# A change to a kernel

A Trainium2 kernel in Tile. Each change is traced through the code before it is run; then its result is given, and at the end why.

## The inputs

From the reference program:

~~~python
D_MODEL = 2048
BATCH = 1
SEQ = 256
DEPTH = 1
CTX_LEN = 256
GRID_W = 64
EPS = 1e-6
N_MOD = 6
CONV_DIM = 2048
CONV_WIDTH = 31
DN_HEADS = 16
DN_DK = 128
DN_DV = 128
DN_QK = DN_HEADS * DN_DK
DN_V = DN_HEADS * DN_DV
SHORT_CONV = 5
CHUNK = 64
PEER_HEADS = 8
PEER_KEYS = 128
PEER_EXPERTS = PEER_KEYS * PEER_KEYS
PEER_QDIM = 256
PEER_HALF = PEER_QDIM // 2
PEER_TOPK = 16
PEER_BLOCK = 128
COL_GLU = 2 * CONV_DIM
COL_QKV = 2 * DN_QK + DN_V
COL_Z = DN_V
COL_AB = 4 * DN_HEADS
COL_BR = 2 * D_MODEL
IN_COLS = COL_GLU + COL_QKV + COL_Z + COL_AB + COL_BR
kernel_name = 'hybrid_conv_gdn_peer_prefix_dit'
_drawn_inputs = setup_inputs
def setup_inputs(seed: int = 0) -> dict:
    key = jax.random.key(seed)
    ks = jax.random.split(key, 28)
    f32 = jnp.float32
    D = D_MODEL
    def nrm(k, shape, scale):
        return jax.random.normal(k, shape, f32) * scale
    dt = jnp.exp(jax.random.uniform(ks[14], (DEPTH, 2, DN_HEADS), f32,
                                    float(np.log(1e-3)), float(np.log(1e-1))))
    return {
        'x': nrm(ks[0], (BATCH, SEQ, D), 1.0),
        'c': nrm(ks[1], (BATCH, D), 1.0),
        'ctx': nrm(ks[2], (BATCH, CTX_LEN, D), 1.0),
        'c_ctx': nrm(ks[3], (D,), 1.0),
        'w_mod': nrm(ks[4], (DEPTH, D, N_MOD * D), 0.5 * D ** -0.5),
        'b_mod': nrm(ks[5], (DEPTH, N_MOD * D), 0.02),
        'norm1_g': 1.0 + nrm(ks[6], (DEPTH, D), 0.05),
        'norm2_g': 1.0 + nrm(ks[7], (DEPTH, D), 0.05),
        'w_in': nrm(ks[8], (DEPTH, D, IN_COLS), D ** -0.5),
        'conv_w': nrm(ks[9], (DEPTH, CONV_WIDTH, CONV_DIM), CONV_WIDTH ** -0.5),
        'conv_b': nrm(ks[10], (DEPTH, CONV_DIM), 0.02),
        'conv_ln_g': 1.0 + nrm(ks[11], (DEPTH, CONV_DIM), 0.05),
        'conv_ln_b': nrm(ks[12], (DEPTH, CONV_DIM), 0.02),
        'w_conv_out': nrm(ks[13], (DEPTH, CONV_DIM, D), CONV_DIM ** -0.5),
        'dn_short_w': nrm(ks[15], (DEPTH, SHORT_CONV, COL_QKV), SHORT_CONV ** -0.5),
        'dn_a_log': jnp.log(jax.random.uniform(ks[16], (DEPTH, 2, DN_HEADS), f32, 1.0, 16.0)),
        'dn_dt_bias': dt + jnp.log(-jnp.expm1(-dt)),
        'dn_norm_g': 1.0 + nrm(ks[17], (DEPTH, DN_DV), 0.05),
        'w_dn_out': nrm(ks[18], (DEPTH, DN_V, D), DN_V ** -0.5),
        'w_out': nrm(ks[19], (DEPTH, D, D), D ** -0.5),
        'peer_w_q': nrm(ks[20], (DEPTH, D, PEER_HEADS * PEER_QDIM), D ** -0.5),
        'peer_key1': nrm(ks[21], (DEPTH, PEER_HEADS, PEER_KEYS, PEER_HALF), PEER_HALF ** -0.5),
        'peer_key2': nrm(ks[22], (DEPTH, PEER_HEADS, PEER_KEYS, PEER_HALF), PEER_HALF ** -0.5),
        'peer_u': nrm(ks[23], (DEPTH, PEER_EXPERTS, D), D ** -0.5),
        'peer_v': nrm(ks[24], (DEPTH, PEER_EXPERTS, D), PEER_HEADS ** -0.5),
        'final_g': 1.0 + nrm(ks[25], (D,), 0.05),
    }
def setup_inputs(seed=0):
    import zlib
    import numpy as np
    out = dict(_drawn_inputs(seed))
    spreads = {}
    factors = {'ctx': 3.62,
     'c_ctx': 5.771,
     'b_mod': 3.448,
     'norm1_g': 4.549,
     'norm2_g': 15.256,
     'conv_b': 37.259,
     'conv_ln_g': 40.247,
     'conv_ln_b': 64.0,
     'dn_norm_g': 7.417}
    for name, (base, spread) in spreads.items():
        noise = np.random.default_rng([zlib.crc32(name.encode()), seed]).standard_normal(out[name].shape)
        drawn = base * np.exp(spread * noise) if base else spread * noise
        out[name] = jnp.asarray(drawn.astype(out[name].dtype))
    for name, factor in factors.items():
        out[name] = (out[name] * factor).astype(out[name].dtype)
    return out
~~~

## The kernel

This version passes the check below. Parts that the changes do not touch are left out, as marked.

~~~python
import heapq
import itertools
from contextlib import ExitStack
import numpy as np
import concourse.bass as bass
import concourse.tile as tile
from concourse import mybir
from concourse._compat import with_exitstack
F32 = mybir.dt.float32
F32R = mybir.dt.float32r
F16 = mybir.dt.float16
I32 = mybir.dt.int32
U32 = mybir.dt.uint32
U16 = mybir.dt.uint16
AF = mybir.ActivationFunctionType
ALU = mybir.AluOpType
AX = mybir.AxisListType
PSUM = bass.MemoryType.PSUM
DRAM = bass.MemoryType.DRAM
P = 128
D = 2048
T = 256
NCH = D // P
H = 16
PH = 8
NK = 128
TOPK = 16
EPS = 1e-6
GRID_W = 64
ROWS = T // GRID_W
CW = 31
GRP = 8
NGRP = NK // GRP
LAG = 6
RAW = 4
LOOK = {"a0": 0, "a1": 1, "a": 2, "b": 3, "b2": 3, "b3": 3, "u": 3, "c": 3}
SPLIT = {"a0": "P", "a1": "VP", "a": "P", "b": "PPPV", "b2": "PV", "b3": "PPPPV", "u": "PVP", "c": "VVVP"}
GLU_A = 8
Z_AT = (1, 4)
GAP = dict(N=1, C0=3, C=3, P0=1, Pv=3, Pk=4, Pq=3, Pn=2, PG=3, PA=3, PD=3, Pat=2, Pkh=2, Pkl=1,
           L0=4, LX=4, LY=4, F0=5, FX=5, FY=5, FZ=2, IT=4, E=4, Z1=5, Z2=5,
           Sv=2, Sr=4, Sn=4, SS=4, So=3, Ss=1, Sf=1, Sa=2, Sg=5, So2=3,
           M=11.5, M0=1.75, MT=3, V=1.75, VS=3, LN=1.5, NW=1, W=7, D=24, RT=4, RC=6, RB=7, H0=32, HP=12, G0=4)
C_ID, C_ONE, C_IO, C_TF, C_TB, C_SF, C_SB, C_BD, C_IC = 0, 128, 256, 384, 512, 640, 768, 896, 1024
C_LC = 1056
C_LF = C_LC + 2 * 5 * 32
C_END = C_LF + 2 * 2 * 128
QTR = 512
M_LAG = 5
MODS = [(v, at, QTR) for at in range(0, 2048, QTR) for v in (1, 0)]
MODS_2 = [(v, at, 1024) for v in (2, 4, 3, 5) for at in (0, 1024)]
Q_BM, Q_N1, Q_N2, Q_CB, Q_LG, Q_LB, Q_FG, Q_GN = 0, 96, 112, 128, 144, 160, 176, 192
Q_SW = 193
Q_C = Q_SW + 48 * 5
Q_AL = Q_C + 32
Q_DT = Q_AL + 32
Q_CW = Q_DT + 32
Q_END = Q_CW + NCH * CW
def constants():
    i = np.arange(P)
    r, c = i[:, None], i[None, :]
# ... lines 62 to 70 left out
    for s in range(7):
        low = ((r >> (s + 1)) == (c >> (s + 1))) & (((r >> s) & 1) == 1) & (((c >> s) & 1) == 0)
        for d, m in enumerate((low, low.T)):
            if s < 5:
                for b in range(4):
                    at = C_LC + (d * 5 + s) * 32
                    f[32 * b:32 * b + 32, at:at + 32] = m[32 * b:32 * b + 32, 32 * b:32 * b + 32]
            else:
                at = C_LF + (d * 2 + s - 5) * P
                f[:, at:at + P] = m
    f[:, C_IO:C_IO + P] = c
    return f
TAGS_A = {
# ... lines 84 to 88 left out
ALIAS_A = {"sq": "De", "ms": "Gs", "rs": "Zf", "acc": "Lg", "abT": "Lg", "g5": "S", "ab": "kts", "al": "vts", "js": "jp", "ht": "at", "row": "De", "ua": "zt", "ut": "zt"}
TAGS_B = {"sm": (1024, 12), "oh": (512, 8), "row": (2048, 1), "slots": (3072, 1), "cw": (2048, 1)}
def tagged(pool, shape, dt, name, tag, tags):
    n = {F32: 4, F32R: 4, F16: 2, U32: 4}[dt]
    for d in shape[1:]:
        n *= d
    assert n <= tags[tag][0], (name, tag, n)
    return pool.tile(shape, dt, name=name, tag=tag, bufs=tags[tag][1])
def chk(t):
    return t.rearrange("p (c t) -> p c t", t=P)
def bc(ap, axis, shape):
    return ap.unsqueeze(axis).to_broadcast(shape)
@with_exitstack
def body(ctx: ExitStack, tc: tile.TileContext, a: dict, out: bass.AP, dbg=None):
    nc = tc.nc
    dbg = dbg or {}
    cst = ctx.enter_context(tc.tile_pool(name="cst", bufs=1))
    strm = ctx.enter_context(tc.tile_pool(name="strm", bufs=2))
    big = ctx.enter_context(tc.tile_pool(name="big", bufs=8))
    dram = ctx.enter_context(tc.tile_pool(name="dram", bufs=1, space=DRAM))
    god = dram.tile([P, H, T], F32, name="god")
    def unit(name, dt=F32, pool=None):
        return (pool or big).tile([P, 8, T], dt, name=name, tag="u8")
    cur = {"phase": "a"}
    raws, parts, made = [], [], [0, 0]
    todo, serial, now = [], itertools.count(), [0]
    def raw_load(src, name="raw"):
        raw = strm.tile([P, 1024], F32, name=name, tag="raw", bufs=RAW)
        if len(src.shape) == 3:
            raw = raw.rearrange("p (j n) -> p j n", j=src.shape[1])
        nc.sync.dma_start(raw, src)
        return raw
    def source(key):
        if key[0] == "peer_v":
            n = key[2]
            return [a["peer_v"][key[1], n // 2][:, 1024 * (n % 2):1024 * (n % 2) + 1024]]
        return [a[key[0]][key[1]][:, 1024 * u:1024 * u + 1024] for u in range(2)]
    nh = dbg.get("heads", H)
    heads = []
    for h in range(nh):
        heads += [64 + h] + ([78 + h] if h >= 2 else []) + [48 + h, 32 + h]
    order = list(heads)
    for n in range(NCH):
        order += [80 + nh - 2 + i for i, at in enumerate(Z_AT) if at == n] + [n, 16 + n]
    order = [("w_in", nt) for nt in order]
    for n in range(NCH):
        order += [("w_in", 112 + n), ("w_dn_out", n)]
    order += [("w_in", 96 + n) for n in range(NCH)]
    order += [(w, n) for w in ("w_conv_out", "w_out", "w_q") for n in range(NCH)]
    together = [[("w_in", 64), ("w_in", 48), ("w_in", 32)],
                [("w_conv_out", n) for n in range(2)], [("w_q", n) for n in range(2)]]
    order += [("peer_u", n) for n in range(LAG * GRP)]
    for g in range(NGRP):
        if 0 < g <= NGRP - LAG:
            order += [("peer_u", (g + LAG - 1) * GRP + n) for n in range(GRP)]
        order += [("peer_v", g, n) for n in range(NCH)]
    if dbg.get("stop") == 1:
        order = [("w_in", nt) for nt in heads + [78 + nh, 0, 1, 2, 3, 4, 79 + nh, 0, 1, 2, 3, 4]]
    srcs = []
    for key in order:
        group = [t for t in together if key in t]
        if not group:
            srcs += [(key, src) for src in source(key)]
        elif key == group[0][0]:
            srcs += [(k, source(k)[u]) for u in range(2) for k in group[0]]
    def load():
        while len(raws) < LOOK[cur["phase"]] and made[0] < len(srcs):
            key, src = srcs[made[0]]
            raws.append((key, raw_load(src)))
            made[0] += 1
    def prep():
        if not raws:
            return
        key, raw = raws.pop(0)
        hi = strm.tile([P, 1024], F32R, name="whi", tag="whi", bufs=3)
        lo = strm.tile([P, 1024], F32R, name="wlo", tag="wlo", bufs=3)
        nc.scalar.copy(hi, raw)
        order = SPLIT[cur["phase"]]
        eng = nc.gpsimd if order[made[1] % len(order)] == "P" else nc.vector
        made[1] += 1
        eng.tensor_tensor(lo, raw, hi.bitcast(F32), ALU.subtract)
        load()
        parts.append((key, hi.rearrange("p (c n) -> p c n", n=P), lo.rearrange("p (c n) -> p c n", n=P)))
    def mm3(ps, wh, wl, ah, al, start, stop):
        nc.tensor.matmul(ps, wh, ah, start=start, stop=False)
        nc.tensor.matmul(ps, wh, al, start=False, stop=False)
        nc.tensor.matmul(ps, wl, ah, start=False, stop=stop)
    def advance(t, g):
        wait = next(g, None)
        if wait is not None:
            heapq.heappush(todo, (t + wait, next(serial), g))
    def start(g):
        advance(now[0], g)
    def step():
        t, _, g = heapq.heappop(todo)
        now[0] = max(now[0], t)
        advance(t, g)
    def drain():
        while todo:
            step()
    def tick():
        now[0] += 1
        while todo and todo[0][0] <= now[0]:
            step()
    def products(keys, acts, sink, first):
        pss = [[cur["psg"].tile([P, T], F32, name="ps_p", tag="g") for _ in acts] for _ in keys]
        halves = 1 if keys[0][0] == "peer_v" else 2
        for u in range(halves):
            ws = [parts.pop(0) for _ in keys]
            assert [w[0] for w in ws] == keys, (ws, keys)
            for c in range(8):
                for ps, (_, wh, wl) in zip(pss, ws):
                    for p_, (ah, al) in zip(ps, acts):
                        mm3(p_, wh[:, c, :], wl[:, c, :], ah[u][:, c, :], al[u][:, c, :],
                            u == 0 and c == 0, u == halves - 1 and c == 7)
                        tick()
            for _ in keys:
                prep()
        for k, ps in enumerate(pss):
            start(sink(first + k, ps))
    def product(key, acts, sink):
        products([key], acts, lambda _, ps: sink(ps), 0)
    def whole(g):
        while True:
            try:
                next(g)
            except StopIteration as e:
                return e.value
    pf = cst.tile([P, Q_CW], F32, name="pf")
    nc.scalar.dma_start(pf, a["params"][:, :Q_CW])
    cc = cst.tile([P, 3, P], F32, name="cc")
    nc.scalar.dma_start(cc, a["consts"][:, C_ID:C_ID + 3 * P].rearrange("p (a b) -> p a b", b=P))
    ident, ones, iota = cc[:, 0, :], cc[:, 1, :], cc[:, 2, :]
    modL = cst.tile([P, 6, NCH], F32, name="modL")
    modC = cst.tile([P, 2, NCH], F32, name="modC")
    def mod_stream(mods, depth):
        seq = [(v, at, w, r) for v, at, w in mods for r in range(0, D, P * 1024 // w)]
        tiles = []
        def following():
            if not seq and cur["phase"] == "a0":
                cur["phase"] = "a"
                load()
            while len(tiles) <= depth and seq:
                v, at, w, r = seq.pop(0)
                src = a["w_mod"][r:r + P * 1024 // w, v * D + at:v * D + at + w]
                tiles.append(raw_load(src.rearrange("(j p) n -> p j n", p=P)))
            return tiles.pop(0)
        return following
    def mod_part(v, at, w, sc, alloc, psum_tile, following, gap):
        n, tall, wide = w // 4, 1024 // w, w // 512
        ps = psum_tile("ps_mod")[:, :n]
        for c in range(0, NCH, tall):
            raw = following()
            for j in range(tall):
                for g in range(4):
                    nc.tensor.matmul(ps[32 * g:32 * g + 32, :], sc[:, c + j, :], raw[:, j, g * n:(g + 1) * n],
                                     start=(c + j == 0), stop=(c + j == NCH - 1), tile_position=(0, 32 * g))
            yield gap
        row = alloc([P, T], tag="row", name="modrow")[:, :n]
        nc.vector.tensor_copy(row, ps)
        yield GAP['MT']
        tr = psum_tile("ps_modt")[:, :n].rearrange("p (j n) -> p j n", j=wide)
        for j in range(wide):
            nc.tensor.transpose(tr[:, j, :], row[:, j * P:(j + 1) * P], ident)
        cols = tr.rearrange("p j (g r) -> p g j r", r=32)
        q, qn = at // P, w // P
        for r, dst in ((0, modL), (1, modC)):
            if r == 0 or v < 2:
                nc.vector.tensor_tensor(dst[:, v, q:q + qn].rearrange("p (g j) -> p g j", j=wide), cols[:, :, :, r],
                                        pf[:, Q_BM + v * NCH + q:Q_BM + v * NCH + q + qn].rearrange(
                                            "p (g j) -> p g j", j=wide), ALU.add)
        yield GAP['MT']
    def newton_steps(x, shape, gap, tag="sm"):
        y, t = cur["work"](shape, tag=tag, name="rsy"), cur["work"](shape, tag=tag, name="rst")
        nc.vector.tensor_scalar(y.bitcast(I32), x.bitcast(I32), -0.5, 1597463007.0, ALU.mult, ALU.add)
        yield gap
        for _ in range(3):
            nc.vector.tensor_tensor(t, y, y, ALU.mult)
            yield gap
            nc.vector.scalar_tensor_tensor(t, t, -0.5, x, ALU.mult, ALU.mult)
            yield gap
            nc.vector.scalar_tensor_tensor(y, t, 1.5, y, ALU.add, ALU.mult)
            yield gap
        return y
    def inverse_rms(acc):
        work, bank = cur["work"], cur["bank"]
        pt = bank("ps_tok")
        for k in range(2):
            nc.tensor.matmul(pt[:, k:k + 1], acc[:, k * P:(k + 1) * P], ones[:, 0:1], start=True, stop=True)
        ms = work([P, 2], tag="ms")
        nc.vector.tensor_scalar(ms, pt[:, 0:2], 1.0 / D, EPS, ALU.mult, ALU.add)
# ... lines 280 to 282 left out
        for k in range(2):
            nc.vector.tensor_scalar(dg[:, k, :], ident, y[:, k:k + 1], None, ALU.mult)
            nc.tensor.matmul(ps[:, k * P:(k + 1) * P], ones, dg[:, k, :], start=True, stop=True)
        return ps
    if True:
        pa = ExitStack()
        wk = pa.enter_context(tc.tile_pool(name="wk", bufs=2))
        psg = pa.enter_context(tc.tile_pool(name="psg", bufs=3, space=PSUM))
        psd = pa.enter_context(tc.tile_pool(name="psd", bufs=5, space=PSUM))
        def work(shape, dt=F32, tag="f2", bufs=None, name=None):
            return tagged(wk, shape, dt, name or tag, ALIAS_A.get(tag, tag), TAGS_A)
        def bank(name, tag="d"):
            return psd.tile([P, 512], F32, name=name, tag=tag, bufs={"d": 2, "s": 1, "p": 1, "m": 1}[tag])
        cur.update(work=work, psg=psg)
        man = tc.manual_schedule()
        man.__enter__()
        swh = pf[:, Q_SW:Q_SW + 240].rearrange("p (a b) -> p a b", b=5)
        nc.vector.tensor_scalar(pf[:, Q_SW:Q_SW + 240], pf[:, Q_SW:Q_SW + 240], 0.5, None, ALU.mult)
        sc = cst.tile([P, NCH, 32], F32, name="sc")
# ... lines 302 to 310 left out
        for c in range(0, NCH, 2):
            for s, nm in enumerate(("ctxT", "xT")):
                tag = "kT" if c < 4 else "vT" if c < 6 else ("kk", "h2")[(c // 2 * 2 + s) % 2]
                t = work([P, 2, T], tag=tag, name=f"x_{s}")
                nc.scalar.dma_start(t, a[nm][:, c:c + 2, :])
                xs[s] += [t[:, 0, :], t[:, 1, :]]
        def mod_bank(name):
            return bank(name, "m")
        following = mod_stream(MODS, 3)
        def mean_squares():
            acc = work([P, 512], tag="acc")
            for c in range(NCH):
                sq = work([P, 2, T], tag="sq")
                for s in range(2):
                    nc.scalar.square(sq[:, s, :], xs[s][c])
                sq = sq.rearrange("p a b -> p (a b)")
                if c == 0:
                    first = sq
                else:
                    nc.vector.tensor_tensor(acc, first if c == 1 else acc, sq, ALU.add)
                yield 1
            ps_ss = bank("ps_ss", "s")
            nc.tensor.matmul(ps_ss, ones, acc, start=True, stop=True)
            ms = work([P, 512], tag="ms")
            nc.vector.tensor_scalar(ms, ps_ss, 1.0 / D, EPS, ALU.mult, ALU.add)
            yield 1
            r = yield from newton_steps(ms, [P, 512], 0, "rs")
            rstd.append(r.rearrange("p (s t) -> p s t", s=2))
        rstd = []
        gs = work([P, 2, NCH], tag="vn", name="gs")
        def scales(q):
            n = QTR // P
            for s, m in enumerate((modC, modL)):
                nc.vector.scalar_tensor_tensor(gs[:, s, n * q:n * q + n], m[:, 1, n * q:n * q + n], 1.0,
                                               pf[:, Q_N1 + n * q:Q_N1 + n * q + n], ALU.add, ALU.mult)
        def split_ab():
            wab = raw_load(a["w_ab"][:, :1024], "wab").rearrange("p (u c n) -> p u c n", u=2, n=64)
            yield
            for u in range(2):
                nc.scalar.copy(abh[u], wab[:, u])
                nc.vector.tensor_tensor(abl[u], wab[:, u], abh[u].bitcast(F32), ALU.subtract)
        abh = [work([P, 8, 64], F32R, tag="ab", name="abh") for _ in range(2)]
        abl = [work([P, 8, 64], F32R, tag="al", name="abl") for _ in range(2)]
        def first_weights():
            yield from split_ab()
            for _ in range(3):
                load()
                yield
                prep()
        cf = unit("cf").rearrange("p a b -> p (a b)")
        nc.scalar.dma_start(cf, a["consts"])
        squares = mean_squares()
        cur["phase"] = "a1"
        weights = first_weights()
        for i, part in enumerate(MODS[:2]):
            for c, _ in enumerate(mod_part(*part, sc, work, mod_bank, following, 0)):
                if c < 7:
                    next(squares, None)
                if c % 4 == 3:
                    next(squares, None)
                if i == 1:
                    next(weights, None)
        for _ in itertools.chain(squares, weights):
            pass
        cur["phase"] = "a0"
        scales(0)
        hh = [[unit(f"hh_{s}{u}", F32R) for u in range(2)] for s in range(2)]
        hl = [[unit(f"hl_{s}{u}", F32R) for u in range(2)] for s in range(2)]
        def normed(c):
            u = c // 8
            ts = [work([P, T], tag="ht") for _ in range(2)]
            for s in range(2):
                nc.vector.tensor_tensor(ts[s], xs[s][c], rstd[0][:, s, :], ALU.mult)
            for s, m in enumerate((modC, modL)):
                nc.vector.tensor_scalar(ts[s], ts[s], gs[:, s, c:c + 1], m[:, 0, c:c + 1], ALU.mult, ALU.add)
                nc.scalar.copy(hh[s][u][:, c % 8, :], ts[s])
            for s in range(2):
                nc.gpsimd.tensor_tensor(hl[s][u][:, c % 8, :], ts[s], hh[s][u][:, c % 8, :].bitcast(F32), ALU.subtract)
        for c in range(QTR // P):
            normed(c)
        csa = pa.enter_context(tc.tile_pool(name="csa", bufs=1))
        ct = csa.tile([P, 2, P], F32, name="ct")
        nc.vector.tensor_copy(ct.rearrange("p a b -> p (a b)"), cf[:, C_TF:C_TF + 2 * P])
        tri = [ct[:, 0, :], ct[:, 1, :]]
        st = csa.tile([P, 2, P], F32R, name="st")
        nc.vector.tensor_copy(st.rearrange("p a b -> p (a b)"), cf[:, C_SF:C_SF + 2 * P])
        c16 = csa.tile([P, 2 * P + 32], F16, name="c16")
        nc.vector.tensor_copy(c16[:, :P], cf[:, :P])
        nc.vector.tensor_copy(c16[:, P:], cf[:, C_BD:C_BD + P + 32])
        id16, bd16, ic16 = c16[:, :P], c16[:, P:2 * P], c16[:, 2 * P:]
        lv = csa.tile([P, C_END - C_LC], U16, name="lv")
        nc.vector.tensor_copy(lv, cf[:, C_LC:C_END])
        diag = csa.tile([P, P], U16, name="diag")
        nc.vector.tensor_copy(diag, cf[:, :P])
        far = csa.tile([P, 2, P], F16, name="far")
# ... lines 406 to 410 left out
        def mods_chain():
            for part in MODS[2:]:
                yield from mod_part(*part, sc, work, mod_bank, following, GAP['M0'])
                mods_done[0] += 1
        start(mods_chain())
        sh = [P, 4, 2, H]
        beta = csa.tile(sh, F32, name="beta")
        ghi = csa.tile(sh, F32R, name="ghi")
        glo = csa.tile(sh, F32R, name="glo")
        egs = csa.tile([P, 3, 2, 4, H], F32, name="egs")
        decayed = []
        def decays():
# ... lines 423 to 445 left out
            nc.vector.tensor_scalar(xb, xa, -1.0, None, ALU.mult)
            nc.vector.tensor_tensor(xb, xa, xb, ALU.min)
            nc.scalar.activation(e1, xb, AF.Exp)
            yield 3
# ... lines 450 to 457 left out
            nc.vector.tensor_tensor(l1, l1, e1, ALU.add)
            nc.vector.tensor_scalar(xa, xa, 0.0, None, ALU.max)
            nc.vector.tensor_tensor(l1, l1, xa, ALU.add)
            yield 2
# ... lines 462 to 468 left out
            for d in range(2):
                for k, m in enumerate((tri[d], st[:, d, :].bitcast(F32), ones)):
                    nc.tensor.matmul(ps_c[:, k, d], m, gg[:, :, d, :], start=True, stop=True)
            nc.scalar.activation(egs, ps_c[:, 0:3], AF.Exp)
            decayed.append(True)
            if "gg" in dbg:
                nc.sync.dma_start(dbg["gg"], gg.rearrange("p a b c -> p (a b c)"))
# ... lines 476 to 479 left out
        for i in range(2):
            pd = csa.tile([P, 2, T + 4], F32, name=f"pad{i}")
# ... lines 482 to 486 left out
        def short_conv(ps, blk, dst):
            n = len(ps)
            i_pad = n_pad[0] % 2
            n_pad[0] += 1
            while busy[i_pad]:
                yield 1
            busy[i_pad] = True
            pd = pads[i_pad]
            dst = dst.rearrange("p (s t) -> p s t", s=n)
# ... lines 496 to 508 left out
            def __init__(x, h):
                x.h, x.kT = h, None
        def in_k(x, ps):
            kT = work([P, 512], tag="kT")
            yield from short_conv(ps, 16 + x.h, kT)
            x.kT = kT
        def in_v(x, ps):
            vT = work([P, 512], tag="vT")
            yield from short_conv(ps, 32 + x.h, vT)
            x.vT = vT
        def in_q(x, ps):
            qT = work([P, T], tag="q")
            yield from short_conv(ps, x.h, qT)
            x.qT = qT
        def in_z(x, ps):
            x.zh = work([P, T], tag="z")
            zt = work([P, T], tag="zt")
            nc.scalar.activation(x.zh, ps[0], AF.Copy, scale=0.5)
            nc.scalar.activation(zt, x.zh, AF.Tanh)
            yield 2
            nc.vector.scalar_tensor_tensor(x.zh, zt, 1.0, x.zh, ALU.add, ALU.mult)
        def prepare(x):
            h, kT = x.h, x.kT
            def log_decays(d):
                lgs = []
                for g_ in (ghi, glo):
                    lg = work(B4, F32R, tag="Lg")
                    nc.gpsimd.tensor_tensor(lg, bc(tri[d], 1, B4), bc(g_[:, :, d, h].bitcast(F32), 2, B4), ALU.mult)
                    lgs.append(lg.rearrange("p a b -> p (a b)"))
                return lgs
# ... lines 539 to 573 left out
            for c in range(4):
                kc = kT[:, c * P:(c + 1) * P]
                nc.tensor.matmul(pg[:, c, :], kc, kc, start=True, stop=True)
            nc.vector.tensor_tensor(x.ng, egs[:, 0, :, :, h], x.nb, ALU.mult)
            nc.vector.tensor_tensor(x.ks, egs[:, 1, :, :, h], rk2, ALU.mult)
# ... lines 579 to 590 left out
            for d in range(2):
# ... lines 592 to 604 left out
                K = work(B4, tag="De")
# ... lines 606 to 613 left out
        def invert(x):
            def expand(t, name):
                o = work(B8, F16, tag="h2", name=name)
                nc.vector.tensor_tensor(o.rearrange("p c (b j) -> p c b j", j=32), bc(t, 2, [P, 8, 4, 32]),
                                        bc(bd16.rearrange("p (b j) -> p b j", j=32), 1, [P, 8, 4, 32]), ALU.mult)
                return o
            def expand_t(t):
                tt = work(C8, F16, tag="c8", name="Tt")
                nc.vector.transpose(tt.rearrange("p c j -> p (c j)"), t.rearrange("p c j -> p (c j)"))
                return expand(tt, "Z")
            def compact(name):
                return bank(name)[:, :T].rearrange("p (c j) -> p c j", j=32)
            def both(v):
                return v.rearrange("p (d c) j -> p d c j", d=2)
# ... lines 628 to 635 left out
            X = work(C8, F16, tag="c8", name="Xc")
            nc.vector.tensor_tensor(X, px, nbb, ALU.mult)
            nc.vector.copy_predicated(both(t), bc(lvc[:, :, 0, :], 2, D4), both(X))
            Z = expand_t(t)
            yield GAP['L0']
            for s in range(1, 5):
# ... lines 642 to 644 left out
                X = work(C8, F16, tag="c8", name="Xc")
# ... lines 646 to 651 left out
                if s < 4:
                    Z = expand_t(t)
                    yield GAP['LY']
            Tf = expand(t, "Tf")
            Z = expand_t(t)
            yield GAP['F0']
            half = [slice(0, 4), slice(4, 8)]
            def product(lhs, rhs, name):
                for d in range(2):
                    p_ = chk(bank(name))
                    for c in range(4):
                        m = 4 * d + c
                        nc.tensor.matmul(p_[:, c, :], lhs[:, m, :], id16 if rhs is None else rhs[:, m, :],
                                         start=True, stop=True)
                    yield half[d], d, p_
            for s in (5, 6):
                X = work(B8, F16, tag="h2", name="X")
# ... lines 669 to 674 left out
                Z = work(B8, F16, tag="h2", name="Z")
# ... lines 676 to 679 left out
            IT = work(B8, F16, tag="h2", name="IT")
            nc.vector.tensor_tensor(IT, bc(id16, 1, B8), Tf, ALU.subtract)
            E = work(B8, F16, tag="h2", name="E")
            yield GAP['IT']
            for d in range(2):
                pe = chk(bank("ps_E"))
                for c in range(4):
                    m = 4 * d + c
                    nc.tensor.matmul(pe[:, c, :], x.kh[:, m, :], Tf[:, m, :], start=True, stop=False)
                    nc.tensor.matmul(pe[:, c, :], x.kl[:, m, :], Tf[:, m, :], start=False, stop=True)
                for c in range(4):
                    m = 4 * d + c
# ... lines 692 to 704 left out
        def scan(x):
            h, kT, qT = x.h, x.kT, x.qT
            def sbank(name):
                return chk(bank(name, "s"))
            oacc = work([P, 2, P], tag="oacc")
            S = [None, None]
            order = ((0, 1, 2, 3), (1, 0, 3, 2))
            def scaled_v(n):
                vb = [work([P, P], tag="vb") for _ in range(2)]
                for d in range(2):
                    c = order[d][n]
                    nc.scalar.activation(vb[d], x.vts[:, c, :], AF.Copy, scale=beta[:, c, d, h:h + 1])
                return vb
            vb = scaled_v(0)
            yield GAP['Sv']
            for n in range(4):
                cs = [order[d][n] for d in range(2)]
                r = vb
                if n > 0:
                    pr = sbank("ps_kS")
                    for d, c in enumerate(cs):
                        nc.tensor.matmul(pr[:, d, :], kT[:, c * P:(c + 1) * P], S[d], start=True, stop=True)
                    r = [work([P, P], tag="r") for _ in range(2)]
                    for d, c in enumerate(cs):
# ... lines 729 to 736 left out
                for d, c in enumerate(cs):
                    nc.tensor.matmul(pn[:, d, :], x.Zf[d][:, c, :], r[d], start=True, stop=True)
                vn = work([P, 2, P], tag="vn")
                nc.scalar.copy(vn, pn[:, 0:2, :])
# ... lines 741 to 743 left out
                if n < 3:
                    pS = sbank("ps_S")
                    S2 = [work([P, P], tag="S") for _ in range(2)]
                    for d, c in enumerate(cs):
                        nc.tensor.matmul(pS[:, d, :], kd[:, d, :], vn[:, d, :], start=True, stop=True)
                    for d, c in enumerate(cs):
                        if n == 0:
                            nc.scalar.copy(S2[d], pS[:, d, :])
                        else:
                            nc.vector.scalar_tensor_tensor(S2[d], S[d], egs[:, 2, d, c, h:h + 1], pS[:, d, :],
                                                           ALU.mult, ALU.add)
                if n == 2:
                    yield GAP['So2']
                if n >= 2:
                    po = sbank("ps_o")
                    for d, c in enumerate(cs):
                        nc.tensor.matmul(po[:, 2 * d, :], qT[:, (c - 2) * P:(c - 1) * P], S[d], start=True, stop=True)
                        nc.tensor.matmul(po[:, 2 * d + 1, :], x.at[d][:, c - 2, :], vn[:, d, :], start=True, stop=True)
                    for d, c in enumerate(cs):
                        oa, eg = oacc[:, c - 2, :], egs[:, 0, d, c, h:h + 1]
                        if n == 2:
                            nc.scalar.copy(oa, po[:, 2 * d + 1, :])
                            nc.vector.scalar_tensor_tensor(oa, po[:, 2 * d, :], eg, oa, ALU.mult, ALU.add)
                        else:
                            nc.vector.scalar_tensor_tensor(oa, po[:, 2 * d, :], eg, oa, ALU.mult, ALU.add)
                            nc.vector.tensor_tensor(oa, po[:, 2 * d + 1, :], oa, ALU.add)
                if n < 3:
                    S = S2
# ... lines 772 to 793 left out
        WPAD = GRID_W + CW - 1
        up, up_done = [None] * NCH, [False] * NCH
        half_a = {}
        def glu_a(n, ps):
            if n % 5 == 0:
                t_ = unit(f"up_{n // 5}").rearrange("p a b -> p (a b)")
                nc.gpsimd.memset(t_, 0.0)
                for j in range(min(5, NCH - n)):
                    up[n + j] = t_[:, j * ROWS * WPAD:(j + 1) * ROWS * WPAD].rearrange("p (r w) -> p r w", r=ROWS)
            half_a[n] = cur["work"]([P, T], tag="ua")
            nc.scalar.activation(half_a[n], ps[0], AF.Copy, scale=0.5)
            yield 1
        def glu_b(n, ps):
            ut = cur["work"]([P, T], tag="ut")
            nc.scalar.activation(ut, ps[0], AF.Tanh, scale=0.5)
            yield 1
            nc.vector.scalar_tensor_tensor(up[n][:, :, 15:15 + GRID_W], ut.rearrange("p (r w) -> p r w", r=ROWS), 1.0,
                                           half_a[n].rearrange("p (r w) -> p r w", r=ROWS), ALU.add, ALU.mult)
            up_done[n] = True
        def glu(n):
            product(("w_in", n), [acts[1]], lambda ps: glu_a(n, ps))
            product(("w_in", 16 + n), [acts[1]], lambda ps: glu_b(n, ps))
# ... lines 816 to 818 left out
        def follow(x, ps):
            yield from in_q(x, ps)
            yield GAP['P0']
            while len(prepared) < x.h or x.kT is None or not decayed:
                yield 1
            if "mark" in dbg:
# ... lines 825 to 833 left out
        def mods_rest():
            following = mod_stream(MODS_2[:nh // 2], 1)
            for part in MODS_2[:nh // 2]:
                yield from mod_part(*part, sc, work, mod_bank, following, GAP['M'])
        first_jobs = [(("w_in", 64), (0, 1)), (("w_in", 48), (0, 1)), (("w_in", 32), (1,))]
        free = [psg.tile([P, T], F32, name="ps_p", tag="g") for _ in range(3)] + [bank("ps_p")[:, :T] for _ in range(2)]
        pss = [[free.pop(0) for _ in seqs] for _, seqs in first_jobs]
        ps_ab = [bank("ps_ab0", "s"), bank("ps_ab1", "p")]
        def first_products(q, which, ab):
            n = QTR // P
            for i in range(n):
                c = n * q + i
                if q and ab and i < n - 2:
                    normed(c + 2)
                u, e = c // 8, c % 8
                if ab:
                    for s in range(2):
                        mm3(ps_ab[s][:64, :T], abh[u][:, e, :], abl[u][:, e, :], hh[s][u][:, e, :], hl[s][u][:, e, :],
                            c == 0, c == NCH - 1)
                        tick()
                for j in which:
                    _, wh, wl = ws[j]
                    for p_, s in zip(pss[j], first_jobs[j][1]):
                        mm3(p_, wh[:, e, :], wl[:, e, :], hh[s][u][:, e, :], hl[s][u][:, e, :], c == 0, c == NCH - 1)
                        tick()
        n_q = D // QTR
        for q in range(n_q):
            while mods_done[0] < 2 * q + 2:
                step()
            if q:
                scales(q)
                for c in range(2):
                    normed(QTR // P * q + c)
            if q == n_q - 1:
                first_products(q - 1, [1, 2], False)
            if q % (n_q // 2) == 0:
                ws = [parts.pop(0) for _ in first_jobs]
                assert [w[0] for w in ws] == [j[0] for j in first_jobs]
            if q < n_q - 1:
                for _ in range(min(M_LAG, len(todo))):
                    step()
                first_products(q, range(3) if q < n_q - 2 else [0], True)
            if q == n_q // 2 - 1:
                cur["phase"] = "a1"
                load()
                for _ in first_jobs:
                    for _ in range(2):
                        if todo:
                            step()
                    prep()
                cur["phase"] = "a0"
        for j, what in enumerate((in_v, in_k, follow)):
            first_products(n_q - 1, [j], j == 0)
            prep()
            start(what(hd[0], pss[j]))
            if j == 0:
                start(decays())
        start(mods_rest())
        for h in range(1, nh):
            x = hd[h]
            product(("w_in", 64 + h), acts, lambda ps: in_v(x, ps))
            if h >= 2:
                z = hd[h - 2]
                product(("w_in", 78 + h), [acts[1]], lambda ps: in_z(z, ps))
            product(("w_in", 48 + h), acts, lambda ps: in_k(x, ps))
            product(("w_in", 32 + h), [acts[1]], lambda ps: follow(x, ps))
        if dbg.get("stop") == 1:
            for h in (nh - 2, nh - 1):
                product(("w_in", 80 + h), [acts[1]], lambda ps: in_z(hd[h], ps))
                for k in range(5):
                    product(("w_in", k), [acts[1]], lambda ps: iter(()))
            drain()
            man.__exit__(None, None, None)
            if "go" in dbg:
                for n in range(nh):
                    nc.sync.dma_start(dbg["go"][:, n], god[:, n, :])
# ... lines 910 to 922 left out
    with ExitStack() as pb:
        cur["phase"] = "b"
        big2 = pb.enter_context(tc.tile_pool(name="big2", bufs=7))
        wk = pb.enter_context(tc.tile_pool(name="wkb", bufs=2))
        psg = pb.enter_context(tc.tile_pool(name="psgb", bufs=3, space=PSUM))
        psd = pb.enter_context(tc.tile_pool(name="psdb", bufs=5, space=PSUM))
        def work(shape, dt=F32, tag="sm", bufs=None, name=None):
            return tagged(wk, shape, dt, name or tag, tag if tag in TAGS_B else "sm", TAGS_B)
        def bank(name, dt=F32):
            return psd.tile([P, 512], dt, name=name, tag="d")
        cur.update(work=work, psg=psg, bank=bank)
        def split(dh, dl, src):
            nc.scalar.copy(dh, src)
            nc.gpsimd.tensor_tensor(dl, src, dh.bitcast(F32), ALU.subtract)
        def add_up(acc, x, eng=nc.gpsimd):
            if acc[0] is None:
                acc[0] = x
            else:
                if acc[1] is None:
                    acc[1] = work([P, T], tag="acc")
                eng.tensor_tensor(acc[1], acc[0], x, ALU.add)
                acc[0] = acc[1]
        def total(acc, name):
            ps = bank(f"ps_{name}")[:, :T]
            nc.tensor.matmul(ps, ones, acc[1], start=True, stop=True)
            return ps
        def at(t, n):
            return t[n // 8][:, n % 8, :]
        gh = [unit(f"gh_{u}", F32R, big2) for u in range(2)]
        gl = [unit(f"gl_{u}", F32R, big2) for u in range(2)]
        def reload():
            tiles = []
            for n in range(NCH + 3):
                if n < NCH:
                    tiles.append(work([P, T], tag="go"))
                    nc.sync.dma_start(tiles[n], god[:, n, :])
                if n >= 3:
                    split(at(gh, n - 3), at(gl, n - 3), tiles[n - 3])
                yield GAP['G0']
        yd = [unit(f"yd_{u}", F32, big2) for u in range(2)]
        cv = [big2.tile([P, 8, T], F32, name=f"cv_{u}", tag="gx", bufs=2) for u in range(2)]
# ... lines 964 to 966 left out
        def gated(gate, ps_y, dst):
            yh = work([P, T], tag="yh")
            nc.scalar.activation(yh, ps_y, AF.Copy, scale=0.5)
            nc.vector.scalar_tensor_tensor(dst, gate, 1.0, yh, ALU.add, ALU.mult)
        conv_done, dn_done = [], []
        def convolution():
            acc = [None, None]
            for n in range(NCH):
                while not up_done[n]:
                    yield 4
                if n % 2 == 0:
# ... lines 978 to 982 left out
                for i in range(1, CW):
                    d_ = cvn[n].rearrange("p (r w) -> p r w", r=ROWS) if i == CW - 1 else pr
                    nc.vector.scalar_tensor_tensor(d_, up[n][:, :, i:i + GRID_W], cw[:, n, i:i + 1], pr, ALU.mult,
                                                   ALU.add)
                    yield GAP['V']
                add_up(acc, cvn[n])
            cur["phase"] = "b2"
            yield 14
            while len(dn_done) < NCH:
                yield 4
            ps_mu = total(acc, "mu")
# ... lines 994 to 1029 left out
        def br_dn(ps):
            gt = work([P, T], tag="gt")
            gates.append(gt)
            nc.scalar.activation(gt, ps[0], AF.Tanh, scale=0.5)
            yield 1
        def dn_out(n, ps):
            gated(gates[n], ps[0], at(yd, n))
            dn_done.append(n)
            yield 1
# ... lines 1039 to 1042 left out
        def br_conv(n, ps):
            nc.scalar.activation(at(gts, n), ps[0], AF.Tanh, scale=0.5)
            yield 1
# ... lines 1046 to 1048 left out
        def conv_out(n, ps):
            mg = work([P, T], tag="mg")
            gated(at(gts, n), ps[0], mg)
            yield 1
            nc.vector.tensor_tensor(mg, mg, at(yd, n), ALU.add)
            split(at(mh, n), at(ml, n), mg)
        if "mark" in dbg:
            print("MARK LN", now[0], len(conv_done))
        while len(conv_done) < 4:
            step()
        if "mark" in dbg:
            print("MARK LN", now[0], len(conv_done))
        mh = [unit(f"mh_{u}", F32R) for u in range(2)]
        ml = [unit(f"ml_{u}", F32R) for u in range(2)]
        products([("w_conv_out", n) for n in range(2)], [(ch, cl)], conv_out, 0)
        x2 = []
        def early_loads():
            yield 10
            for u in range(2):
                x2.append(unit(f"x2_{u}"))
                nc.sync.dma_start(x2[u], a["xT"][:, 8 * u:8 * u + 8, :])
                yield GAP['D']
            x2.append(unit("keys", F32, big2).rearrange("p a b -> p (a b)"))
            nc.sync.dma_start(x2[2], a["keys"])
# ... lines 1073 to 1080 left out
        x2d = dram.tile([P, NCH, T], F32, name="x2d")
        ss2 = [None, None]
        def w_out(n, ps):
            xo = at(x2, n)
            nc.vector.scalar_tensor_tensor(xo, ps[0], modL[:, 2, n:n + 1], xo, ALU.mult, ALU.add)
            yield 1
            sq = work([P, T], tag="sqv")
            nc.scalar.square(sq, xo)
            add_up(ss2, sq, nc.vector)
# ... lines 1090 to 1092 left out
        def save_x2():
            for u in range(2):
                yield GAP['D']
                nc.sync.dma_start(x2d[:, 8 * u:8 * u + 8, :], x2[u])
# ... lines 1097 to 1130 left out
        slots = work([P, 3, T], tag="slots")
        wd = [dram.tile([4, P, 2048], F32, name=f"wd{q}") for q in range(4)]
        pss = [None, None]
        def top16(v, i, src):
            nc.vector.max(v[:, 0:8], src)
            nc.vector.max_index(i[:, 0:8], v[:, 0:8], src)
            nc.vector.match_replace(src, v[:, 0:8], src, -3e38)
            nc.vector.max(v[:, 8:16], src)
            nc.vector.max_index(i[:, 8:16], v[:, 8:16], src)
# ... lines 1140 to 1209 left out
        def one_hots(t):
            oa = work([P, P], tag="oh", name="oa")
            ob = work([P, P], tag="oh", name="ob")
            nc.vector.tensor_scalar(oa, iota, slots[:, 0, t:t + 1], slots[:, 2, t:t + 1], ALU.is_equal, ALU.mult)
            nc.vector.tensor_scalar(ob, iota, slots[:, 1, t:t + 1], None, ALU.is_equal)
            return oa, ob
        def dump(t64, raw):
            for q in range(4):
                nc.sync.dma_start(wd[q][t64], raw[q])
                dumped.append(q)
                if t64 == 3 and q == 0:
                    ready(0)
                yield GAP['D']
# ... lines 1223 to 1240 left out
        def routing():
            while len(chosen) < 4:
                yield 2
            for tt in range(2):
                yield from route(tt)
                for k in range(2):
                    yield from weights(2 * tt + k)
# ... lines 1248 to 1250 left out
        def u_sink(g, j, ps):
            nc.scalar.activation(G[g][:, j, :], ps[0], AF.Gelu_apprx_tanh)
            yield 1
        def u_group(g):
            if g % 6 < 4:
                G[g] = unit(f"G{g}", F32)
            else:
                G[g] = big2.tile([P, 8, T], F32, name=f"G{g}", tag="gx", bufs=2)
            for j in range(GRP):
                product(("peer_u", g * GRP + j), act2, lambda ps: u_sink(g, j, ps))
# ... lines 1261 to 1290 left out
        def v_group(g):
            ph, pl = hp[g]
            for n in range(NCH):
                if n == 4 and g + 1 < NGRP:
                    ready(g + 1)
                product(("peer_v", g, n), [([ph], [pl])], lambda ps: v_sink(g, n, ps))
        x3, ss3 = [], [None, None]
        def reload_x():
            for u in range(2):
                x3.append(unit(f"x3_{u}", F32))
                nc.sync.dma_start(x3[u], x2d[:, 8 * u:8 * u + 8, :])
                yield GAP['D'] / 2
        def ready(g):
            start(hidden(g))
# ... lines 1305 to 1339 left out
def feature_tiles(w):
    n = w.shape[1] // P
    return np.ascontiguousarray(w.reshape(NCH, P, n, P).transpose(2, 1, 0, 3)).reshape(n, P, NCH * P)
def columns(v):
    return np.moveaxis(v.reshape(v.shape[:-1] + (-1, P)), -1, 0).reshape(P, -1)
# ... lines 1345 to 1349 left out
    for at, v in (
        (Q_BM, columns(i["b_mod"][0])), (Q_N1, columns(i["norm1_g"][0])), (Q_N2, columns(i["norm2_g"][0])),
        (Q_CB, columns(i["conv_b"][0])), (Q_LG, columns(i["conv_ln_g"][0])), (Q_LB, columns(i["conv_ln_b"][0])),
        (Q_FG, columns(i["final_g"])), (Q_GN, columns(i["dn_norm_g"][0])),
        (Q_CW, i["conv_w"][0].reshape(CW, NCH, P).transpose(2, 1, 0).reshape(P, -1)),
        (Q_SW, i["dn_short_w"][0].reshape(5, 48, P).transpose(2, 1, 0).reshape(P, -1)),
# ... lines 1356 to 1381 left out
def kernel(**inputs):
# ... lines 1383 to 1386 left out
    for name, arr in layout(inputs).items():
        arrays[f"in_{name}_dram"] = arr
        args[name] = nc.dram_tensor(f"in_{name}_dram", arr.shape, mybir.dt.from_np(arr.dtype),
                                    kind="ExternalInput").ap()
    out = nc.dram_tensor("out_0_dram", (P, NCH, T), F32, kind="ExternalOutput").ap()
# ... lines 1392 to 1397 left out
~~~

## The check

Each version is built for the chip and then run in the instruction-level simulator with its race detector on. The run must end, and the outputs must be finite and agree with the reference within bounds. A version can fail by a data race, a semaphore race, a deadlock, NaN or inf, wrong values, a read of memory that it has not written, or a refusal by the build. The simulator fills memory that was never written with NaN and refuses most reads of bytes that still belong to an earlier tile. Tile gives a tile its slot at its first write; tiles of one tag take their slots in the order in which the code first writes them, while other ready work may be reordered; a deadlock over slots is found when the kernel is built. The race detector takes semaphore waits and drains, with what follows from them, as order. Queue order serves between TensorE's matmuls and transposes, except in the row-tile case below; on another engine it does not order a compute instruction's write after an earlier compute instruction's read, whatever the distance. It also counts as data races, when nothing orders them, two engines on one PSUM bank and 32-partition quadrant, reads included; two matmuls from different row tiles of one tiling mode into one bank and quadrant; and two Pool instructions in which different Q7 cores both read or both write the same 16 partitions, the cores being counted from each operand's start partition. A wait on an engine's compute instruction covers its earlier compute instructions. Most reads of SBUF or PSUM bytes last written under another tensor's name are refused, padding included.

## Change 1, to the kernel above

~~~diff
--- before.py
+++ after.py
@@ -368,7 +368,7 @@
                     next(squares, None)
                 if c % 4 == 3:
                     next(squares, None)
-                if i == 1:
+                if c % 2:
                     next(weights, None)
         for _ in itertools.chain(squares, weights):
             pass
@@ -869,19 +869,24 @@
             if q % (n_q // 2) == 0:
                 ws = [parts.pop(0) for _ in first_jobs]
                 assert [w[0] for w in ws] == [j[0] for j in first_jobs]
-            if q < n_q - 1:
-                for _ in range(min(M_LAG, len(todo))):
-                    step()
-                first_products(q, range(3) if q < n_q - 2 else [0], True)
-            if q == n_q // 2 - 1:
+            if q == n_q - 1:
+                break
+            for _ in range(min(M_LAG, len(todo))):
+                step()
+            half = q == n_q // 2 - 1
+            if half:
                 cur["phase"] = "a1"
-                load()
-                for _ in first_jobs:
-                    for _ in range(2):
-                        if todo:
-                            step()
-                    prep()
+            for j in range(3 if q < n_q - 2 else 1):
+                first_products(q, [j], j == 0)
+                if half:
+                    if raws:
+                        prep()
+                    load()
+            if half:
+                step()
+                prep()
                 cur["phase"] = "a0"
+                prep()
         for j, what in enumerate((in_v, in_k, follow)):
             first_products(n_q - 1, [j], j == 0)
             prep()
~~~

### Trace

1. The diff by hunk.
   - Hunk 1: `next(weights, None)` fires at odd `c` of both leading mod parts, instead of at every `c` of part 1. It touches tags `raw` (4 slots), `whi`/`wlo` (3 slots each) and the tiles `abh`/`abl`.
   - Hunk 2a: `if q == n_q - 1: break` replaces the two guards for the last quarter.
   - Hunk 2b: the single `first_products(q, range(3) or [0], True)` becomes one call per `j`, with `ab` only for `j == 0`.
   - Hunk 2c: at q = 1, a guarded `prep()` and a `load()` follow each `j`; then come `step()`, `prep()`, phase "a0", `prep()`. The old code did three `prep()` calls there, with up to two steps before each.

2. Hunk 1, the trips. For `w = 512`, `tall = 2`, so `mod_part` yields 8 times for chunks and twice more, `c` = 0..9. Odd `c` gives five advances in part 0, and `first_weights` needs exactly five: load wab; split wab and load w0; prep w0; prep w1; prep w2. Each `prep` calls `load()`, and phase "a1" has LOOK 1. After the fifth advance `parts` is w0, w1, w2 and `raws` is [w3]. The old code reached the same state in part 1.

3. Does hunk 1 jam the four `raw` slots? First writes run m0 m1 m2 m3 m4 A m5 m6 w0 m7 m8 w1 m9 m10 w2 w3 m11 (A is wab). Reads run m0 m1 m2 m3 A m4 m5 w0 m6 m7 w1 w2 m8.
   - w0 is write 8 (from 0) and needs five releases: m0..m3 and A, whose reads are written before it.
   - m7 is write 9 and needs m4, read by matmuls in the same step; m4 was write 4, so nothing circles.
   - m10 is write 13 and needs m7, write 9.
   - w3 is write 15 and needs twelve: m0..m7, A, w0, w1, w2, all read before it.
   - m11 needs m8, write 10.
   After that w3 keeps one slot and the mod stream rotates through three. The only loads ahead of the reads they need are on the sync queue, with those reads on TensorE, so no cycle forms.

4. Do the moved ACT copies starve TensorE in part 0? The copies of A and w0..w2 wait for loads that need earlier reads only. The `ps_ss` matmul needs the squares and falls at part 1, `c = 6`, after the copies. Row and square tiles (tag "De") keep their relative order, since the `squares` advances are unchanged. Hunk 1 holds.

5. Hunk 2a. At q = 3 the old code skipped both guarded blocks, and `break` comes after `first_products(q - 1, [1, 2], False)`. The effect is equal.

6. Hunk 2b: does the split by `j` read columns of `hh`/`hl` before they exist? At q = 1, `normed(4)` and `normed(5)` run before the call, and the `j = 0` pass has `ab` true, so `normed(c + 2)` runs for i = 0, 1: columns 6 and 7. The passes for j = 1 and 2 come later and read columns 4..7. For q = 0 all four columns exist already. The accumulators sit in separate tiles of padded banks, each with its own start at c = 0, so group order within a bank is untouched. Ticks per quarter stay at 28. This closes on `if q and ab and i < n - 2: normed(c + 2)`.

7. Hunk 2c, first three preps. Do w3..w5 overwrite weights still needed? w0 serves c = 0..7, and its last read is the q = 1, j = 0 pass. `prep()` after that pass writes w3's `whi` and `wlo` into w0's slots and loads w4. After j = 1, w4 takes w1's slots; after j = 2, w5 takes w2's. The order is right. State now: `parts` = w3, w4, w5; `raws` = [w6]; all three slots of `whi` and of `wlo` are held by weights not yet read.

8. Hunk 2c, the tail. `step()` has work: the six parts of `mods_chain` span about 120 units and roughly half are done. Then `prep()` finds `raws` = [w6] and writes `nc.scalar.copy(hi, raw)` for w6 into a fourth `whi`, with `bufs=3`. It loads w7 because the phase is still "a1". After the phase becomes "a0", the second `prep()` does the same for w7, a fifth. The old code made three preps here and left w6 as a raw. Question: who frees a slot for w6?

9. The oldest holder is w3. It is popped at q = 2 (`q % (n_q // 2) == 0`) as `ws[0]`, is read by `first_products(2, [0], True)`, and last by `first_products(3, [0], True)` in the closing loop. All these reads are written after w6's copy. The quarter-2 products read `hh[s][1]` columns 0..3, written by `nc.scalar.copy(hh[s][u][:, c % 8, :], ts[s])` in `normed(8)` onwards. That is ACT work placed behind the w6 copy. So ACT holds at w6 until w3 is released; w3 is released by TensorE matmuls; those matmuls need `hh` from ACT behind that copy. w4 and w5 free no earlier: their quarter-2 reads need the same columns. The Trainium skill's PSUM page states that ScalarE and VectorE queues are strict FIFO, so the chip cannot step around the blocked copy.

10. The same ring closes elsewhere. The `wlo` subtract of w6 has `made[1]` = 6 under "VP", hence VectorE, where `normed` also computes `ts`. The w7 subtract is on Pool, which writes `hl`.

11. Could reordering save it? The block is under `tc.manual_schedule()`. Step 3 shows a load may wait for a read written later, but that read is on another engine and does not need the blocked queue. Here the work needed sits behind the blocked instruction on its own engine. If the builder moved ready ACT, VectorE and Pool work ahead of w6 and w7, the ring would open: raws w6 and w7 would take two of four slots, the mod stream would run on the other two, and w3 would finish. How manual scheduling treats one engine's order is not printed, so this remains open.

12. Remaining places under that alternative. `parts` would carry w6, w7 and then w8 onwards in the order of `srcs`, so the key asserts still match. The bodies of `decays`, `follow` and `short_conv` are partly left out and are not needed here.

13. Weighing. Hunk 1, the `break` and the split products hold. The two trailing preps raise the live weight pairs from three to five against three slots, and the fourth write waits for reads that need later work on the waiting engine. With engine order kept as written, this is a slot deadlock, which the build finds before any value is computed. The remaining doubt is reordering inside an engine. The forecast is a deadlock.

Verdict before the run: it deadlocks (chance of passing: 10 in 100).

### Result

The version deadlocked.

~~~text
DeadlockException: Deadlock detected!
Tile raw_1071 (needed by I-1072, InstDMACopy from kernel.py::119) is waiting for a slot of tag 'raw' (without tag= or offset=, a tile's tag is its name) of pool 'strm' (bufs=4); all of that tag's slots are held by raw_1032, raw_1049, raw_1051, raw_1065.
Tile whi_1061 (needed by I-1063, InstTensorCopy from kernel.py::165) is waiting for a slot of tag 'whi' (without tag= or offset=, a tile's tag is its name) of pool 'strm' (bufs=3); all of that tag's slots are held by whi_1007, whi_1045, whi_936.
If the tiles on a line above must be live at the same time, raise bufs= for their tag or give some of them another tag.
  line 1397, in kernel: with tile.TileContext(nc, schedule_with_timeline_sim=True) as tc:
~~~

## Trying a fix

Steps 8 to 10 found it: `whi_1061`, with its copy `I-1063`, is w6's fourth `whi`; `whi_936`, `whi_1007` and `whi_1045` are w3 to w5. `raw_1071` waits as a consequence. Both preps after `step()` must go; moving the phase line alone would leave them.

~~~diff
--- before.py
+++ after.py
@@ -885,7 +885,5 @@
             if half:
                 step()
-                prep()
                 cur["phase"] = "a0"
-                prep()
         for j, what in enumerate((in_v, in_k, follow)):
             first_products(n_q - 1, [j], j == 0)
~~~

Three preps remain, one after each pass of quarter 1; each reuses the slot of a weight whose last read is already written. `parts` then holds w3 to w5 and `raws` holds w6, as in the passing kernel, and the closing loop preps w6 after w3's last read. The new risk is the mod stream, which advances by fewer steps here and shares four `raw` slots; w6 takes one and leaves three. The moved early preps were scheduled before the deadlock, so little else should be hidden. Chance of passing: 90 in 100.

The patched version passed the check.

The pass confirms that three weight pairs fit in the half-way block, and that the interleaved conversions and the moved `first_weights` build and run together; no run tested either hunk alone, nor on a chip. The patch cures the fault and adds no order. It gives up the early conversions of w6 and w7 and w7's early load. That `whi_1061` is w6 was inferred from the count, not printed. The message also offers a larger `bufs=`, which no run tried.

## Why change 1 failed

The rule is the check's: a tile gets its slot at its first write and waits while all its tag's slots are held, and a circle of such waits is found at the build. The tag `whi` has `bufs=3`. Before the change the half-way block made exactly three preps, one for each weight already read through, and left w6 as a raw tile until the closing loop had written w3's last read.

On a chip. The build stops while the instructions are being ordered, so no program exists and nothing reaches a chip.

The trace in hindsight. The forecast was right, and for the right cause. Steps 7 to 9 decided it, and they hold.

The result settles the doubt of step 11 for this build: it did not move enough work ahead of the blocked copy to free a slot. The message shows no `wlo` line, so the VectorE and Pool rings of step 10 are unconfirmed. The `raw` tag ran out as well; with the two preps removed, that wait went too. Step 11 let the mod stream run on two `raw` slots only under its alternative, which was not run. Step 8's "roughly half are done" rests on the start value of `mods_done`, which is set in left-out lines.

To carry over. When a change moves or adds calls that allocate from a fixed-slot tag, count the tiles still unread at each call against `bufs`. Then check that the read which frees the slot depends neither on the waiting write itself nor on work queued behind that write on its own engine.
